# A change to a kernel

A Trainium2 kernel in raw Bass. Each change is traced through the code before it is run; then its result is given, and at the end why.

## The inputs

From the reference program:

~~~python
D_MODEL = 2048
BATCH = 1
SEQ = 256
DEPTH = 1
RET_HEADS = 4
RET_QK_DIM = 64
RET_V_DIM = 128
RET_WIDTH = RET_HEADS * RET_V_DIM
RET_CHUNK = 128
RET_COLS = 2 * RET_HEADS * RET_QK_DIM + 2 * RET_WIDTH
RWKV_HEADS = 8
RWKV_HEAD_DIM = 64
RWKV_WIDTH = RWKV_HEADS * RWKV_HEAD_DIM
RWKV_DECAY_RANK = 96
RWKV_A_RANK = 96
RWKV_GATE_RANK = 256
RWKV_GN_EPS = 64e-5
RWKV_COLS = 3 * RWKV_WIDTH + RWKV_DECAY_RANK + RWKV_A_RANK + RWKV_GATE_RANK
MOBA_HEADS = 8
MOBA_HEAD_DIM = 128
MOBA_WIDTH = MOBA_HEADS * MOBA_HEAD_DIM
MOBA_BLOCK = 256
MOBA_TOPK = 3
MOBA_Q_CHUNK = 32
MOBA_COLS = 3 * MOBA_WIDTH
NEG_INF = -1e30
MIX_WIDTH = RET_WIDTH + RWKV_WIDTH + MOBA_WIDTH
IN_COLS = RET_COLS + RWKV_COLS + MOBA_COLS
D_FF = 5632
CONV_WIDTH = 3
NORM_EPS = 1e-6
D_MIX = D_MODEL
D_FOURIER = D_MIX // 2
N_FOURIER_GROUPS = 4
FOURIER_GROUP = D_FOURIER // N_FOURIER_GROUPS
D_MLSTM = D_MIX - D_FOURIER
N_MLSTM_HEADS = 4
HEAD_V = D_MLSTM // N_MLSTM_HEADS
HEAD_QK = HEAD_V // 2
def setup_inputs(seed=0):
    out = dict(first_inputs(seed))
    for name, value in second_inputs(seed + 1).items():
        if name != "x":
            out[name + "_2"] = value
    return out
def setup_inputs(seed=0):
    import zlib
    import numpy as np
    out = dict(_drawn_inputs(seed))
    spreads = {}
    factors = {'rwkv_w_up': 8.0,
     'rwkv_a0': 8.0,
     'rwkv_k_k': 8.0,
     'rwkv_k_a': 8.0,
     'rwkv_ln_w': 8.0,
     'rwkv_ln_b': 8.0,
     'ffn_conv_b': 8.0,
     'norm_mix': 3.687,
     'norm_ffn': 3.528,
     'norm1_w_2': 8.0,
     'mlstm_norm_w_2': 28.191,
     'norm2_w_2': 8.0,
     'b_conv_2': 8.0,
     'norm_f_w_2': 7.708}
    for name, (base, spread) in spreads.items():
        noise = np.random.default_rng([zlib.crc32(name.encode()), seed]).standard_normal(out[name].shape)
        drawn = base * np.exp(spread * noise) if base else spread * noise
        out[name] = __import__('jax').numpy.asarray(drawn.astype(out[name].dtype))
    for name, factor in factors.items():
        out[name] = (out[name] * factor).astype(out[name].dtype)
    return out
~~~

## The kernel

This version passes the check below. Parts that the changes do not touch are left out, as marked.

~~~python
from contextlib import ExitStack, contextmanager
import numpy as np
import concourse.bass as bass
from concourse import mybir
F32 = mybir.dt.float32
F32R = mybir.dt.float32r
ALU = mybir.AluOpType
ACT = mybir.ActivationFunctionType
AX_X = mybir.AxisListType.X
P = 128
S = 256
D = 2048
KT = D // P
DFF = 5632
NFF = DFF // 512
SLAB = 1024
RING = 4
# ... lines 18 to 26 left out
DOWN_HALF = NFF * 4
B2 = B1_DOWN + 2 * DOWN_HALF
# ... lines 29 to 40 left out
NCOLS = _at
# ... lines 42 to 49 left out
N_KEPT = TABS["id64"][0] + TABS["id64"][1]
# ... lines 51 to 64 left out
    at = {}
# ... lines 66 to 71 left out
def rows_made(u):
# ... lines 73 to 77 left out
    at = {}
    for u, spot in zip(range(*units), spots):
# ... lines 80 to 91 left out
def tables():
    t = np.zeros((P, NTABS), np.float32)
    def put(name, a):
        at, n = TABS[name]
        t[:, at:at + n] = np.asarray(a, np.float64).reshape(P, n)
    i = np.arange(P)
    row, col = i[:, None], i[None, :]
# ... lines 99 to 125 left out
        self.n, self.i, self.per, self.last = {}, None, {}, None
    def up(self, sem):
        self.n[sem] = self.n.get(sem, 0) + 1
        v = self.n[sem]
        self.last = (sem, v if self.i is None else v + self.per.get(sem, 0) * self.i)
        return sem, 1
    @contextmanager
    def loop(self, eng, count, per):
        before = dict(self.n)
# ... lines 135 to 137 left out
        for sem in set(self.n) | set(per):
# ... lines 139 to 141 left out
        self.i, self.per, self.last = None, {}, None
class Semaphores:
    def __init__(self, nc, ctx):
        def new(name):
            return ctx.enter_context(nc.semaphore(name))
# ... lines 147 to 149 left out
        self.step = new("step")
# ... lines 151 to 176 left out
        self.f_abs = new("f_abs")
# ... lines 178 to 187 left out
        self.gates = new("gates")
# ... lines 189 to 194 left out
        self.gt_ready = new("gt_ready")
# ... lines 196 to 253 left out
        self.rows_made = new("rows_made")
# ... lines 255 to 264 left out
        self.slab_used = new("slab_used")
# ... lines 266 to 271 left out
        self.turned = new("turned")
        self.turned_out = new("turned_out")
        self.tx = new("tx")
        self.u_done = new("u_done")
        self.u_out = new("u_out")
        self.u_ready = new("u_ready")
        self.val_tap = new("val_tap")
# ... lines 279 to 284 stand in the diff
        self.y_full = new("y_full")
        self.y_gated = new("y_gated")
        self.y_out = new("y_out")
        self.y_ready = new("y_ready")
        self.yc = new("yc")
        self.yc_sq = new("yc_sq")
def build(nc, wstream, adastream, x_in, cols_in, conv_in, tabs_in, rw_in, wg_in, out):
    ctx = ExitStack()
    with ctx:
        sem = Semaphores(nc, ctx)
# ... lines 295 to 298 left out
        def sb(name, shape, dt=F32, offset=None):
            size = (int(np.prod(shape[1:])) * 4 + 31) // 32 * 32
            if offset is None:
                offset = base + used[0]
                used[0] += size
                assert used[0] <= total - 64, (name, used[0], total)
            t = nc.alloc_sbuf_tensor_at(name, shape, dt, offset=offset)
            return t, offset
        raw, _ = sb("raw", [P, RING, SLAB])
        whi, _ = sb("whi", [P, RING, SLAB], F32R)
        wlo, _ = sb("wlo", [P, RING, SLAB], F32R)
        hi_h, _ = sb("hi_h", [P, KT * S + 128], F32R)
        lo_h, _ = sb("lo_h", [P, KT * S + 128], F32R)
        hhi, mhi = (hi_h[:, a:a + KT * S].rearrange("p (k s) -> p k s", s=S) for a in (0, 32))
        hlo, mlo = (lo_h[:, a:a + KT * S].rearrange("p (k s) -> p k s", s=S) for a in (0, 32))
        gshi, gs_at = sb("gshi", [P, 2, 4, S], F32R)
        gslo, _ = sb("gslo", [P, 2, 4, S], F32R)
        ada_raw, _ = sb("ada_raw", [P, 2, 2048])
        acc, _ = sb("acc", [P, 2, 2, 256])
        cols, _ = sb("cols", [P, NCOLS])
        conv, _ = sb("conv", [P, 2, NFF, 32])
        modc, _ = sb("modc", [P, 192])
        cact, _ = sb("cact", [P, 32])
        tabs, _ = sb("tabs", [P, N_KEPT])
        colA, _ = sb("colA", [P, 16])
        mu1, _ = sb("mu1", [P, 20])
        cw, _ = sb("cw", [P, 32])
        small, _ = sb("small", [P, 256])
        rstd, _ = sb("rstd", [P, S])
        stat, _ = sb("stat", [P, 8])
# ... lines 329 to 335 stand in the diff
        bank = [psum[:, b, :] for b in range(8)]
        def tab(name):
            a, n = TABS[name]
            return tabs[:, a:a + n]
        def col(name, i, n=1):
            return cols[:, COLS[name] + i:COLS[name] + i + n]
        ident, ones, blk64 = tab("ident"), tab("ones"), tab("blk64")
        def page(i):
            if i < 15:
                return arena[:, i, :]
            if i < 19:
                return xT[:, 4 * (i - 15):4 * (i - 14), :].rearrange("p a s -> p (a s)")
            return gsf[:, i - 19, :]
# ... lines 349 to 354 left out
        def start_place(k, s):
            if k == 0:
                return ada_raw[:, s, :]
            return arena[:, 4 * k - 4 + 2 * s:4 * k - 2 + 2 * s, :].rearrange("p a n -> p (a n)")
# ... lines 359 to 380 left out
        scores = arena[:, 11:13, :].rearrange("p a n -> p (a n)")[:, 0:1536].rearrange("p (h n) -> p h n", n=384)
# ... lines 382 to 384 left out
        MOBA = [(7, 8, 9, 14), (10, 1, 5, 2)]
        MIXED1 = [13, 15, 14, 2]
        def rows(h):
            return slice(64 * h, 64 * h + 64)
        def pe_mix1(pe, st, mm, part, spot):
            def group(g, k0=0, k1=GS, kks=(0, 1)):
                assert st["slabs"] == g * GS + k0, (st["slabs"], g, k0)
                st["slabs"] = g * GS + k1 if kks[-1] == 1 else g * GS + k0
                part(g * GS, pair_of(g), k0, k1, "tok" if g in (G_TV, G_MV0, G_MV1) else None, None, kks)
# ... lines 394 to 396 left out
            def fill(n):
                for _ in range(n):
# ... lines 399 to 405 left out
            spot()
# ... lines 407 to 601 left out
            def moba_scores(n):
                q, k, _, _ = MOBA[n]
# ... lines 604 to 652 left out
        def act_mix1(act, copy, fn, his):
# ... lines 654 to 695 left out
            for n in range(8):
# ... lines 697 to 701 left out
                copy(halves(7 + n // 2)[:, n % 2, :], bank[(6, 4, 5)[n % 3]]).then_inc(sem.turned_out, 1)
            ahead = [G_TV * GS + 3]
# ... lines 704 to 706 left out
            for t in range(4):
# ... lines 708 to 711 left out
                for l in range(1, 6):
                    act.wait_ge(sem.u_done, 5 * t + l)
                    copy(UM, bank[4].rearrange("p (m t) -> p m t", t=P)).then_inc(sem.u_out, 1)
                    upto(f + 2 + l)
                act.wait_ge(sem.tx, t + 1)
                copy(WZ, bank[4].rearrange("p (m t) -> p m t", t=P), scale=-1.0).then_inc(sem.wz, 1)
                upto(f + 8)
                act.wait_ge(sem.qy, t + 1)
                copy(tiles(15)[:, t, :], bank[5][:, S:2 * S]).then_inc(sem.y_out, 1)
# ... lines 721 to 751 left out
            def moba_turned(n, h):
                act.wait_ge(sem.mo_turned, 4 * n + h + 1)
                copy(scores[:, h, :], bank[(6, 4, 5, 6)[h]][:, 0:384]).then_inc(sem.mo_pt, 1)
            def moba_out(n):
                act.wait_ge(sem.mo_values, n + 1)
                copy(page(MOBA[n][3]), flat(2)).then_inc(sem.mo_out, 1)
            def mixed_hi(k):
                act.wait_ge(*((sem.ret_out, 1), (sem.rw_out, 1), (sem.mo_out, 1), (sem.mo_out, 2))[k])
                copy(mhi[:, 4 * k:4 * k + 4, :], tiles(MIXED1[k])).then_inc(sem.mix_hi, 1)
# ... lines 761 to 782 left out
        def dve_mix1(dve, at, st, tt, ts, stt, unit_rows):
            V = nc.vector
            ts(mu1[:, 0:16], col("mu", 0, 16), -1.0, 1.0, ALU.mult, ALU.add).then_inc(*at.up(sem.step))
            ts(mu1[:, 16:20], col("k_a", 0, 4), -1.0, 1.0, ALU.mult, ALU.add).then_inc(*at.up(sem.mu1_ready))
            for e, g in enumerate(LEAVING):
# ... lines 788 to 790 left out
                for j in range(4):
                    c = 4 * g + j
                    t = tiles(g)[:, j, :]
                    stt(t[:, 1:S], pair(pair_of(g))[:, j, 0:S - 1], col("mu", c), t[:, 1:S], ALU.mult, ALU.add).then_inc(*at.up(sem.rw_mixed if j == 3 else sem.step))
            unit_rows()
            V.memset(page(12), 1.0).then_inc(*at.up(sem.step))
            one = at.last
            for j in range(4):
                ts(tiles(10)[:, j, :], tiles(1)[:, j, :], col("k_k", j), None, ALU.mult).then_inc(*at.up(sem.kk0 if j == 3 else sem.step))
            dve.wait_ge(*one)
            V.memset(page(12).rearrange("p (c s) -> p c s", s=64)[:, :, 0:1], 0.0).then_inc(*at.up(sem.step))
            dve.wait_ge(sem.lora_out, 1)
            ts(page(4), page(4), -EXP_HALF, None, ALU.mult).then_inc(*at.up(sem.step))
            dve.wait_ge(*at.last)
            V.tensor_tensor_scan(page(7), page(12), page(4), 0.0, ALU.mult, ALU.add).then_inc(*at.up(sem.cl))
            dve.wait_ge(*at.last)
            tt(page(4), page(7), page(4), ALU.subtract).then_inc(*at.up(sem.clx))
            unit_rows()
            dve.wait_ge(sem.lora_out, 2)
            for j in range(4):
                ts(tiles(12)[:, j, :], tiles(5)[:, j, :], col("k_a", j), mu1[:, 16 + j:17 + j], ALU.mult, ALU.add).then_inc(*at.up(sem.step))
# ... lines 812 to 816 left out
            for j in range(4):
                ts(tiles(13)[:, j, :], tiles(13)[:, j, :], col("r_k", j), None, ALU.mult).then_inc(*at.up(sem.rk_ready if j == 3 else sem.step))
            dve.wait_ge(sem.kk_sum, 1)
            ts(page(11), flat(2), 1e-24, None, ALU.max).then_inc(*at.up(sem.kk_ms))
# ... lines 821 to 825 left out
            V.reciprocal(page(11), page(11)).then_inc(*at.up(sem.step))
# ... lines 827 to 844 left out
            for t in range(4):
# ... lines 846 to 855 left out
                V.tensor_copy(XM[:, :, 64:128], bank[5][:, 0:S].rearrange("p (m v) -> p m v", v=64)).then_inc(*at.up(sem.step))
# ... lines 857 to 860 left out
                tt(TT, eye, MT, ALU.subtract).then_inc(*at.up(sem.step))
                dve.wait_ge(sem.mt_turned, t + 1)
                tt(TM, eye, bank[6].rearrange("p (m t) -> p m t", t=P), ALU.subtract).then_inc(*at.up(sem.t_ready))
                dve.wait_ge(*at.last)
                tt(MT, L1T, level(1), ALU.mult).then_inc(*at.up(sem.mt))
                for l in range(1, 6):
# ... lines 867 to 872 left out
                    if l < 5:
                        tt(TM, TM, bank[5].rearrange("p (m t) -> p m t", t=P), ALU.subtract).then_inc(*at.up(sem.step))
                    tt(TT, TT, bank[6].rearrange("p (m t) -> p m t", t=P), ALU.subtract).then_inc(*at.up(sem.t_ready))
# ... lines 876 to 878 left out
                for cc in range(2):
                    tt(FT[:, t, cc::2, :], bank[(6, 4)[cc]][:, 0:P].rearrange("p (b j) -> p b j", j=64),
                       tab("id64").unsqueeze(1).broadcast_to([P, 2, 64]), ALU.add).then_inc(*at.up(sem.f_out if cc else sem.step))
            pcv = pc[:].rearrange("p (t c) -> p t c", c=4)
            def decayed(c, src):
                tt(mstate[:, c % 2, :, :], src, pcv[:, :, c:c + 1].broadcast_to([P, 4, 64]), ALU.mult).then_inc(*at.up(sem.m_ready))
# ... lines 885 to 902 left out
            stt(page(15), flat(2), -1.0 / 64, page(15), ALU.mult, ALU.add).then_inc(*at.up(sem.yc))
            dve.wait_ge(sem.gn_var, 1)
            ts(page(4), flat(2), 1.0 / 64, 64e-5, ALU.mult, ALU.add).then_inc(*at.up(sem.gn_ms))
# ... lines 906 to 912 left out
            V.reciprocal(page(4), page(4)).then_inc(*at.up(sem.step))
# ... lines 914 to 916 left out
            ts(page(0), flat(2), 1.0 / P, EPS, ALU.mult, ALU.add).then_inc(*at.up(sem.ret_ms))
            def moba_bias(n):
                for h in range(4):
# ... lines 920 to 922 left out
                    stt(mscores[:, h, 0:P], alibi[:, P:S], slope, o[:, 0:P], ALU.mult, ALU.add).then_inc(*at.up(sem.step))
                    stt(mscores[:, h, P:P + S], alibi, slope, o[:, P:P + S], ALU.mult, ALU.add).then_inc(*at.up(sem.mo_biased))
                dve.wait_ge(*at.last)
                V.tensor_reduce(small[:, 0:4], mscores[:, :, 0:P], AX_X, ALU.max).then_inc(*at.up(sem.step))
                V.tensor_reduce(small[:, 4:8], mscores[:, :, P:P + S], AX_X, ALU.max).then_inc(*at.up(sem.step))
                dve.wait_ge(*at.last)
                ts(small[:, 0:8], small[:, 0:8], -1.0, None, ALU.mult).then_inc(*at.up(sem.mo_max))
            def moba_norm(n):
                dve.wait_ge(sem.mo_exp, n + 1)
                V.reciprocal(small[:, 8:16], small[:, 8:16]).then_inc(*at.up(sem.step))
                dve.wait_ge(*at.last)
                for h in range(4):
                    for ib in range(2):
                        s = mscores[:, h, P * ib:P + S * ib]
                        c = 8 + 4 * ib + h
                        ts(s, s, small[:, c:c + 1], None, ALU.mult).then_inc(*at.up(sem.mo_p if h == 3 and ib else sem.step))
# ... lines 939 to 942 left out
            for j in range(4):
                y = tiles(15)[:, j, :]
                ts(y, y, col("ln_w", j), col("ln_b", j), ALU.mult, ALU.add).then_inc(*at.up(sem.step))
# ... lines 946 to 952 left out
            V.reciprocal(page(0), page(0)).then_inc(*at.up(sem.step))
# ... lines 954 to 963 left out
            for k, pg in enumerate(MIXED1):
                dve.wait_ge(sem.mix_hi, k + 1)
                tt(mlo[:, 4 * k:4 * k + 4, :], tiles(pg), mhi[:, 4 * k:4 * k + 4, :].bitcast(F32),
                   ALU.subtract).then_inc(*at.up(sem.mix_split))
                if k == 0:
                    unit_rows()
        MQ, MK, MV, MU, MG, MY, MF = 0, 1, (2, 3), (4, 5), (6, 7), (8, 9), (10, 11)
        ORDER2 = ("q", "k", "v0", "u0", "v1", "u1", "g0", "g1")
        KEPT2 = {"q": MQ, "k": MK, "v0": MV[0], "v1": MV[1], "u0": MU[0], "u1": MU[1], "g0": MG[0], "g1": MG[1]}
# ... lines 973 to 984 stand in the diff
        pf0, pf1 = page(21)[:, 0:256], page(21)[:, 256:384]
        pb0, pb1 = page(21)[:, 384:512], page(21)[:, 512:768]
        PARTS = ((pf0, 0, slice(0, S), 0), (pf1, 1, slice(P, S), 0), (pb1, 1, slice(0, S), 1), (pb0, 0, slice(0, P), 1))
        inv = page(22)[:, 0:512]
# ... lines 989 to 995 stand in the diff
                if s == 3:
                    st["free"][g % 2] = (sem.kept, 10 + g)
                st["slabs"] = GS * g + 2 * s + 2
                if st["slabs"] in SPOTS2:
                    spot()
            halves_done = [3 * 2 * GS]
            def advance(n):
                for _ in range(n):
                    g, k = divmod(halves_done[0], 2 * GS)
                    part(B2 + g * GS, g % 2, k // 2, k // 2 + 1, "tok" if ORDER2[g][0] in "vu" else None, None, (k % 2,))
                    halves_done[0] += 1
                    st["slabs"] = halves_done[0] // 2
                    if k == 2 * GS - 1:
                        st["free"][g % 2] = (sem.kept, 10 + g)
                        spot()
            def head_scores(h):
# ... lines 1012 to 1020 left out
                for bk, row in ((5, row_m), (6, row_s)):
                    for d in range(2):
                        r = 32 * d + h
                        ins = mm(bank[bk][:, d * S:(d + 1) * S], ident[BOTH, r:r + 1].broadcast_to([64, P]), row[BOTH, :],
# ... lines 1025 to 1033 left out
            def head_values(h):
# ... lines 1035 to 1037 left out
                for t in range(2):
                    ch = slice((h % 2) * S + t * P, (h % 2) * S + (t + 1) * P)
# ... lines 1040 to 1049 left out
            def fourier_tokens(n):
# ... lines 1051 to 1055 left out
                for dt in range(2):
                    for tb in range(2):
                        c = (n % 2) * S + dt * P
                        ins = mm(bank[(4, 5)[dt]], halves(MU[n // 2])[:, tb, c:c + P], dft[:, tb, :], tb == 0, tb == 1)
                        if tb:
# ... lines 1061 to 1064 left out
                for o in range(2):
                    for dt in range(2):
                        for cs in range(2):
                            ins = mm(bank[6][:, o * S:(o + 1) * S], dft[:, dt, cs * S + o * P:cs * S + (o + 1) * P],
                               a[:, dt, cs * S:(cs + 1) * S], o == 0 and dt == 0 and cs == 0, dt == 1 and cs == 1)
                            if o and dt and cs:
                                ins.then_inc(sem.dft_done, 1)
# ... lines 1072 to 1096 stand in the diff
            pe.wait_ge(sem.rows_out, 1)
            for tb in range(2):
                ins = mm(bank[5][:, tb * 64:(tb + 1) * 64], row_c[BOTH, tb * P:(tb + 1) * P], ident[BOTH, 0:64],
                   tb == 0, True)
                if tb:
                    ins.then_inc(sem.ccol, 1)
# ... lines 1103 to 1139 left out
            spot()
        def act_mix2(act, copy, fn, his):
            def kept(name):
                g = ORDER2.index(name)
                act.wait_ge(sem.slab_used, B2 + (g + 1) * GS)
                f, scale = (ACT.Sigmoid, 1.0) if name[0] == "g" else (ACT.Copy, P ** -0.5 if name == "q" else 1.0)
                nc.scalar.activation(page(KEPT2[name]), flat(g % 2), f, scale=scale).then_inc(sem.kept, 1)
            def ahead(g, s, n=2):
                n0 = B2 + g * GS + 2 * s + 3
                his(n0, n0 + n)
# ... lines 1150 to 1164 left out
            def fourier_a(n):
                for dt in range(2):
                    act.wait_ge(sem.dft_done, 3 * n + dt + 1)
                    a = halves(12)[:, dt, :]
                    copy(a[:, 0:S], bank[4 + dt][:, 0:S])
                    copy(a[:, S:2 * S], bank[4 + dt][:, S:2 * S], scale=-1.0).then_inc(sem.dft_out, 1)
# ... lines 1171 to 1179 stand in the diff
            act.wait_ge(sem.f_abs, 1)
            fn(f_abs, f_abs, ACT.Exp).then_inc(sem.f_exp, 1)
            act.wait_ge(sem.f_exp, 1)
            fn(f_abs, f_abs, ACT.Ln, bias=1.0).then_inc(sem.f_ln, 1)
            for s in range(1, 4):
                ahead(1, s)
            kept("k")
            for s in range(4):
                ahead(2, s)
            kept("v0")
            def upto(f):
                his(0, B2 + 3 * GS + f // 2 + 4)
# ... lines 1192 to 1222 left out
            kept("g1")
            def mixed_hi(k):
                act.wait_ge(*((sem.dft_out, 6 * k + 6) if k < 2 else (sem.y_gated, k - 1)))
                copy(mhi[:, 4 * k:4 * k + 4, :], tiles(MIXED2[k])).then_inc(sem.mix_hi, 1)
            mixed_hi(0)
            fourier_y(3)
            for k in range(1, 4):
# ... lines 1230 to 1258 stand in the diff
            tt(row_c[FWD], gi[FWD], row_b[FWD], ALU.subtract).then_inc(*at.up(sem.step))
            dve.wait_ge(*at.last)
            tt(row_c[BWD], gi[BWD], row_b[BWD], ALU.add).then_inc(*at.up(sem.rows_out))
            dve.wait_ge(*at.last)
            V.tensor_tensor_scan(row_m[FWD], zero, row_c[FWD], -3e38, ALU.add, ALU.max).then_inc(*at.up(sem.step))
            V.tensor_copy(row_m[BWD], row_c[BWD]).then_inc(*at.up(sem.step))
# ... lines 1265 to 1269 left out
            stt(row_s[FWD], row_b[FWD], -1.0, row_m[FWD], ALU.mult, ALU.subtract).then_inc(*at.up(sem.step))
            tt(row_s[BWD], row_b[BWD], row_m[BWD], ALU.subtract).then_inc(*at.up(sem.step))
            dve.wait_ge(*at.last)
            ts(row_m[BOTH], row_m[BOTH], -1.0, None, ALU.mult).then_inc(*at.up(sem.rows_out))
            dve.wait_ge(sem.ccol, 1)
            V.tensor_copy(ccol.rearrange("p b (d x) -> p b d x", d=2),
# ... lines 1276 to 1280 left out
            def head(h, s):
                if s == 0:
# ... lines 1283 to 1285 left out
                    V.tensor_copy(pf0[:, P:S], m[:, P:S]).then_inc(*at.up(sem.step))
# ... lines 1287 to 1292 left out
                if s == 1:
                    dve.wait_ge(sem.den_made, h + 1)
                    dve.wait_ge(sem.floor_made, h + 1)
                    stt(inv, bank[5], -1.0, floor_, ALU.mult, ALU.max).then_inc(*at.up(sem.step))
# ... lines 1297 to 1299 left out
                    V.reciprocal(inv, inv).then_inc(*at.up(sem.step))
# ... lines 1301 to 1306 left out
                if s == 3:
                    dve.wait_ge(sem.hsum, h + 1)
                    ts(hrms, bank[5][:, 0:S], 1.0 / S, EPS, ALU.mult, ALU.add).then_inc(*at.up(sem.hms))
                    dve.wait_ge(sem.hsd, h + 1)
                    V.reciprocal(hrms, hrms).then_inc(*at.up(sem.step))
                    dve.wait_ge(*at.last)
                    for t in range(2):
                        stt(tiles(MY[h // 2])[:, 2 * (h % 2) + t, :], bank[4][:, t * S:(t + 1) * S],
                            col("mlstm_norm", 2 * h + t), hrms, ALU.mult, ALU.mult).then_inc(*at.up(sem.m_out if t else sem.step))
            def mixed_lo(k):
                dve.wait_ge(sem.mix_hi, 4 + k + 1)
                tt(mlo[:, 4 * k:4 * k + 4, :], tiles(MIXED2[k]), mhi[:, 4 * k:4 * k + 4, :].bitcast(F32),
                   ALU.subtract).then_inc(*at.up(sem.mix_split))
# ... lines 1320 to 1340 left out
        def _(sp):
# ... lines 1342 to 1353 left out
            def ada(s, per=0, i=0):
                u = st["unit"]
                m = 2 * u + s + 2 * per * i
                if s and by_pe(u - 1):
                    sp.wait_ge(sem.ada_rows, rows_made(u - 1))
# ... lines 1359 to 1440 left out
            sp.wait_ge(sem.slab_used, B2)
# ... lines 1442 to 1445 left out
            sp.dma_start(small[:], wg_in).then_inc(sem.tables2_landed, 16)
# ... lines 1447 to 1457 left out
        def _(pool):
            def stretch(n0, n1, step):
                with pool.Fori(0, (n1 - n0) // RING) as i:
                    for q in range(0, RING, step):
                        pool.wait_ge(sem.hi_ready, n0 + q + 1 + RING * i)
                        nc.gpsimd.tensor_tensor(wlo[:, q, :], raw[:, q, :], whi[:, q, :].bitcast(F32),
                                                     ALU.subtract).then_inc(sem.lo_ready, 1)
# ... lines 1465 to 1467 left out
        def _(act):
            def copy(out_, in_, scale=1.0):
                return nc.scalar.activation(out_, in_, ACT.Copy, scale=scale)
            def fn(out_, in_, f, **kw):
                return nc.scalar.activation(out_, in_, f, **kw)
            def hi(n, per=0, i=0):
# ... lines 1474 to 1477 left out
                if n >= RING:
                    act.wait_ge(sem.slab_used, n - RING + 1 + per * i)
                copy(whi[:, q, :], raw[:, q, :]).then_inc(sem.hi_ready, 1)
# ... lines 1481 to 1518 left out
            def gs_hi(n0, b, kk):
                kc = kk % NFF
                act.wait_ge(sem.g_made, NFF * b + (kk % NFF + 1 if kk < NFF else NFF))
                if kk >= 2:
                    act.wait_ge(sem.slab_used, n0 + 4 * (kk - 1))
                copy(gshi[:, kk % 2, :, :], gT[:, 4 * kc:4 * kc + 4, :]).then_inc(sem.gs_hi, 1)
# ... lines 1525 to 1603 left out
            for i in range(GS):
                act.wait_ge(sem.u_ready, i + 1)
                copy(hhi[:, 2 * i:2 * i + 2, :], start_u(i)).then_inc(sem.h_hi, 1)
# ... lines 1607 to 1618 left out
        def _(pe):
            st = {"free": {0: None, 1: None}, "finished": 0}
            def mm(o, lhsT, rhs, start, stop=True):
                return nc.tensor.matmul(o, lhsT, rhs, start=start, stop=stop, skip_group_check=True)
            def product(o, lh, ll, rh, rl, start, stop):
                mm(o, lh, rh, start, False)
                mm(o, ll, rh, False, False)
                return mm(o, lh, rl, False, stop)
# ... lines 1627 to 1629 left out
            def slab(n, p, rh, rl, first, last, per=0, i=0, kks=(0, 1)):
                ready(n, per, i)
                q = n % RING
                for kk in kks:
                    for j in range(4):
# ... lines 1635 to 1637 left out
                        if kk == 1 and j == 3:
                            ins.then_inc(sem.slab_used, 1)
            def slab_tok(n, p, k, first, last, kks=(0, 1)):
                ready(n)
                q = n % RING
                for kk in kks:
                    w = slice(kk * 512, (kk + 1) * 512)
                    for tb in range(2):
# ... lines 1646 to 1650 left out
                        if kk == 1 and tb == 1:
                            ins.then_inc(sem.slab_used, 1)
            def slab_down(n, p, rh, rl, first, last, per=0, i=0, final=False):
# ... lines 1654 to 1656 left out
                for kk, tb in sorted(steps, key=lambda s: s[1]) if final else steps:
# ... lines 1658 to 1663 left out
                    if kk == 1 and tb == 1:
                        ins.then_inc(sem.slab_used, 1)
# ... lines 1666 to 1682 left out
            def ada_half(u, s, place, rows):
                for k in range(8):
                    kt = 8 * s + k
# ... lines 1686 to 1690 left out
            def spot():
# ... lines 1692 to 1703 left out
            def part(n0, p, k0, k1, form=None, h_at=None, kks=(0, 1), h=(hhi, hlo)):
# ... lines 1705 to 1754 left out
            def up(n0, b, h0, segments):
                done = 0
                gb = NFF * b
                def body(t, i, per, units):
                    for half in range(2):
                        p = 1 - half
                        free = (sem.free_val, sem.free_gate)[half]
                        if i is None and t == 0:
                            pe.wait_ge(*st["free"][p])
                        else:
                            pe.wait_ge(free, gb + t + (0 if i is None else i))
                        for k in range(GS):
                            if units == 1 and half == 1 and k == 2:
                                finish(0, per, 0 if i is None else i)
                            if i is None and t == 0 and half == 0:
                                pe.wait_ge(sem.h_ready, h0 + k + 1)
                            slab(n0 + 2 * GS * t + half * GS + k, p, mhi[:, 2 * k:2 * k + 2, :],
                                 mlo[:, 2 * k:2 * k + 2, :], k == 0, k == GS - 1, 2 * GS * per, 0 if i is None else i)
                        if units == 2:
                            finish(0, units * per, 0 if i is None else i)
                for turns, units in segments:
                    if done == 0:
                        body(0, None, 0, units)
                        done, turns = 1, turns - 1
                    before = st["finished"]
                    with pe.Fori(0, turns) as i:
                        body(done, i, 1, units)
                    st["finished"] = before + units * turns
                    done += turns
            def down(n0, b, N, x0, units):
# ... lines 1785 to 1797 left out
                def turn(pg, p, tbs=(0, 1)):
                    for tb in tbs:
                        for j in range(4):
                            ins = nc.tensor.transpose(pair(p)[:, j, tb * P:(tb + 1) * P],
                                                      halves(pg)[:, tb, j * P:(j + 1) * P], ident)
                            if tb and j == 3:
# ... lines 1804 to 1840 left out
                for tb in range(2):
                    pe.wait_ge(sem.down_out, 5 * b + 4 + tb)
                    turn(12, 2, (tb,))
# ... lines 1844 to 1862 left out
            for n, (g, i) in enumerate(TOGETHER):
# ... lines 1864 to 1869 left out
                    start_sums(i + 1)
                slab(n, pair_of(g), hhi[:, 2 * i:2 * i + 2, :], hlo[:, 2 * i:2 * i + 2, :], i == 0, i == GS - 1)
            st.update(unit=MIX_UNITS1[0], units=MIX_UNITS1, spots=SPOTS1, slabs=3 * GS, after_taken={MIX_UNITS1[0]: 8})
            pe_mix1(pe, st, mm, part, spot)
            output(B1_OUT, MIX1, 1, 0, (sem.mix_split, 0, 2))
            up(B1_UP, 0, 8, [(NFF, 2)])
# ... lines 1876 to 1882 stand in the diff
        @block.vector
        def _(dve):
            at = Count()
            V = nc.vector
            st = {"unit": 0}
            def tt(o, a, b, op_):
                return V.tensor_tensor(o, a, b, op_)
            def ts(o, a, s1, s2, op0, op1=ALU.bypass):
                if s2 is None:
                    return V.tensor_scalar(o, a, s1, None, op0)
                return V.tensor_scalar(o, a, s1, s2, op0, op1)
            def stt(o, a, s, b, op0, op1):
                return V.scalar_tensor_tensor(out=o, in0=a, scalar=s, in1=b, op0=op0, op1=op1)
            def modulation(u, static=True, per=0, i=0):
                dve.wait_ge(sem.ada_sum, u + 1 + per * i)
                s = bass.ds(2 * u + 2 * per * i, 2) if per else slice(2 * u, 2 * u + 2)
                b = bass.ds(COLS["bada"] + 2 * u + 2 * per * i, 2) if per else \
                    slice(COLS["bada"] + 2 * u, COLS["bada"] + 2 * u + 2)
                tt(modc[:, s], ffn_sums, cols[:, b], ALU.add).then_inc(*at.up(sem.step))
            def rows(u, b=0):
                dve.wait_ge(sem.ada_rows, rows_made(u))
                if u > 1:
                    dve.wait_ge(sem.ada_sum, u - (u < START_UNITS))
                V.tensor_copy(acc[:, b, 0, :], bank[6 + u % 2 if u < START_UNITS else 7][:, 0:256]
                              ).then_inc(*at.up(sem.acc_ready))
            def taken(u0, u1):
                tt(modc[:, 2 * u0:2 * u1], bank[7][:, sums_at + 2 * u0:sums_at + 2 * u1],
                   col("bada", 2 * u0, 2 * (u1 - u0)), ALU.add).then_inc(*at.up(sem.sums_taken))
            def sums_of(i):
                return bank[7][:, i * 256:(i + 1) * 256]
            def products(kts, src, base, c0, used_at=None):
                marks = st["marks"]
                for kt in kts:
                    w = src[:, (kt - base) * 256:(kt - base + 1) * 256]
                    o = sums_of(kt % 2)
                    c = cact[:, c0 + kt:c0 + kt + 1]
                    signal = sem.ada_used if kt == used_at else sem.step
                    if kt < 2:
                        dve.wait_ge(*marks[kt])
                        ts(o, w, c, None, ALU.mult).then_inc(*at.up(signal))
                    else:
                        dve.wait_ge(*marks[kt % 2])
                        stt(acc[:, 0, 1, :] if kt == KT - 1 else o, w, c, o, ALU.mult, ALU.add).then_inc(*at.up(signal))
                    marks[kt % 2] = at.last
# ... lines 1927 to 1947 left out
            def unit_rows():
                u = st["spot"]
                st["spot"] += 1
                if u > st["unit"]:
                    rows(u - 1)
            def norm0():
                dve.wait_ge(sem.sq_used, 4)
                ts(rstd[:], bank[0][:, 0:S], 1.0 / D, EPS, ALU.mult, ALU.add).then_inc(*at.up(sem.ms_ready))
                dve.wait_ge(sem.sd_ready, 1)
                V.reciprocal(rstd[:], rstd[:]).then_inc(*at.up(sem.step))
                dve.wait_ge(*at.last)
            def norm(N):
                n = 2 if N == 2 else 1
                dve.wait_ge(sem.sq_used, 4 * (NORMS[N] + 1))
                V.tensor_copy(ms_part[:, 0:n * S], bank[6][:, 0:n * S]).then_inc(*at.up(sem.norm_dve))
                dve.wait_ge(sem.norm_pe, 2 * NORMS[N] - 1)
                if N == 2:
                    ts(stat[:, 2:4], bank[6][:, 0:2], 1.0 / D, EPS, ALU.mult, ALU.add).then_inc(*at.up(sem.step))
                    dve.wait_ge(*at.last)
                    ts(stat[:, 4:6], stat[:, 2:4], EPS, None, ALU.mult).then_inc(*at.up(sem.step))
                    dve.wait_ge(*at.last)
                    stt(stat[:, 0:2], bank[6][:, 2:4], 1.0 / D, stat[:, 4:6], ALU.mult, ALU.add).then_inc(*at.up(sem.ms_ready))
                else:
                    ts(stat[:, 0:2], bank[6][:, 0:2], 1.0 / D, EPS, ALU.mult, ALU.add).then_inc(*at.up(sem.ms_ready))
                dve.wait_ge(sem.sd_ready, NORMS[N] + 1)
                V.reciprocal(stat[:, 0:2 * n], stat[:, 0:2 * n]).then_inc(*at.up(sem.norm_dve))
                dve.wait_ge(sem.norm_pe, 2 * NORMS[N])
            def modulated(N, h0, gain, u0, up_at=None):
                shift, scale = u0, u0 + 16
                stt(colA[:], modc[:, scale:scale + 16], 1.0, col(gain, 0, 16), ALU.add, ALU.mult).then_inc(*at.up(sem.step))
                if N == 2:
                    dve.wait_ge(*at.last)
                    tt(colA[:], colA[:], col("norm_final", 0, 16), ALU.mult).then_inc(*at.up(sem.step))
# ... lines 1981 to 1985 left out
                def low(i):
                    dve.wait_ge(sem.h_hi, h0 + i + 1)
                    for j in range(2):
                        c = 2 * i + j
                        stt(lo_[:, c, :], norm_u(i)[:, j, :], modc[:, shift + c:shift + c + 1],
                            hi_[:, c, :].bitcast(F32), ALU.add, ALU.subtract).then_inc(*at.up(sem.h_ready if j else sem.step))
# ... lines 1992 to 2016 left out
            def lo2(n, per=0, i=0):
# ... lines 2018 to 2021 left out
                tt(wlo[:, q, :], raw[:, q, :], whi[:, q, :].bitcast(F32), ALU.subtract).then_inc(*at.up(sem.lo2_ready))
# ... lines 2023 to 2028 left out
            def gs_lo(b, kk, per=0, i=0):
# ... lines 2030 to 2032 left out
                tt(gslo[:, kk % 2, :, :], src, gshi[:, kk % 2, :, :].bitcast(F32), ALU.subtract).then_inc(*at.up(sem.gs_lo))
            def ffn(n0, b, segments):
                done = 0
                for turns, units, own in segments:
                    u0 = st["unit"]
                    first, last = done == 0, done == NFF - 1
                    with at.loop(dve, turns, {sem.lo2_ready: GS - first, sem.gs_lo: 2 * last, sem.cw_ready: 1, sem.free_val: 1, sem.free_gate: 1,
# ... lines 2040 to 2042 left out
                        for half in range(2):
# ... lines 2044 to 2079 left out
                            for j in range(4):
# ... lines 2081 to 2083 left out
                                stt(t[:, j, o], u[:, j, f], cw[:, c + 2:c + 3], t[:, j, o], ALU.mult, ALU.add).then_inc(*at.up((sem.free_val, sem.free_gate)[half] if j == 3 else sem.step))
# ... lines 2085 to 2133 left out
            tt(gain2[:], col("norm_final", 0, 16), col("norm_final", 0, 16), ALU.mult).then_inc(*at.up(sem.step))
            V.memset(bank[6][:, 0:256], 0.0).then_inc(*at.up(sem.step))
            V.memset(bank[7], 0.0).then_inc(*at.up(sem.psum_zero))
# ... lines 2137 to 2139 left out
            for i in range(GS):
# ... lines 2141 to 2147 left out
                tt(u, xT[:, two, :], rstd[:].unsqueeze(1).broadcast_to([P, 2, S]), ALU.mult).then_inc(*at.up(sem.step))
# ... lines 2149 to 2154 left out
                stt(colA[:, two], modc[:, scale], 1.0, col("norm_mix", 2 * i, 2), ALU.add, ALU.mult).then_inc(*at.up(sem.step))
# ... lines 2156 to 2269 left out
~~~

## The check

Each version is built for the chip and then run in the instruction-level simulator with its race detector on. The run must end, and the outputs must be finite and agree with the reference within bounds. A version can fail by a data race, a semaphore race, a deadlock, NaN or inf, wrong values, a read of memory that it has not written, or a refusal by the build. The simulator fills memory that was never written with NaN and refuses most reads of bytes that still belong to an earlier tile. The race detector takes semaphore waits and drains, with what follows from them, as order. Queue order serves between TensorE's matmuls and transposes, except in the row-tile case below; on another engine it does not order a compute instruction's write after an earlier compute instruction's read, whatever the distance. It also counts as data races, when nothing orders them, two engines on one PSUM bank and 32-partition quadrant, reads included; two matmuls from different row tiles of one tiling mode into one bank and quadrant; and two Pool instructions in which different Q7 cores both read or both write the same 16 partitions, the cores being counted from each operand's start partition. A wait on an engine's compute instruction covers its earlier compute instructions. Most reads of SBUF or PSUM bytes last written under another tensor's name are refused, padding included.

## Change 1, to the kernel above

~~~diff
--- before.py
+++ after.py
@@ -279,6 +279,7 @@
         self.wg_hi = new("wg_hi")
         self.wg_ready = new("wg_ready")
         self.wz = new("wz")
+        self.wz0 = new("wz0")
         self.x_landed = new("x_landed")
         self.x_made = new("x_made")
         self.x_ready = new("x_ready")
@@ -329,7 +330,8 @@
         gain2, _ = sb("gain2", [P, 16])
         pc, _ = sb("pc", [P, 16])
         xT, _ = sb("xT", [P, KT, S])
-        arena, _ = sb("arena", [P, 15, 1024])
+        arena, arena_at = sb("arena", [P, 15, 1024])
+        wgs, _ = sb("wgs", [P, 2, KT, P], F32R, offset=arena_at + 4 * 4096)
         gT = arena[:, 0:11, :].rearrange("p a (b s) -> p (a b) s", s=S)
         gsf, _ = sb("gs_pages", [P, 4, 1024], F32, offset=gs_at)
         psum = ctx.enter_context(nc.psum_tensor("psum", [P, 8, 512], F32))
@@ -973,12 +975,15 @@
         MIXED2 = (MF[0], MF[1], MY[0], MY[1])
         def kept2(name):
             return 9 + ORDER2.index(name) + 1
-        wg_hi, wg_lo = gslo[:, 0, 0, :], gslo[:, 0, 1, :]
+        def gate_columns(part):
+            return wgs[:, part].rearrange("p k (g r) -> p k g r", r=32)[:, :, :, 0:4]
+        wg_in4 = small[:].rearrange("p (k g h) -> p k g h", g=4, h=4)
         dft = halves(19)
-        gate_tok = page(22)[:, 0:256].rearrange("p (k b c) -> p k b c", k=2, b=2)
-        gate_in = page(22)[:, 512:544].rearrange("p (b c) -> p b c", c=16)
-        f_min = page(22)[:, 544:560].rearrange("p (b c) -> p b c", c=8)
-        f_abs = page(22)[:, 560:576].rearrange("p (b c) -> p b c", c=8)
+        gate_bias = stat[:, 6:7]
+        gate_one = page(22)[:, 768:784]
+        FORGET = slice(64, 128)
+        gate_in = page(22)[:, 0:256]
+        f_min, f_abs = page(22)[FORGET, 256:512], page(22)[FORGET, 512:768]
         row_c, row_m, row_b, row_s = (tiles(14)[:, k, :] for k in range(4))
         FWD, BWD, BOTH = slice(0, 32), slice(32, 64), slice(0, 64)
         ccol = pc[:].rearrange("p (b r) -> p b r", r=8)
@@ -989,7 +994,7 @@
         floor_ = page(22)[:, 512:1024]
         hsq, hrms = page(13)[:, 0:512], page(13)[:, 512:768]
         mask_f, mask_b = page(20)[:, S:2 * S], page(20)[:, 0:S]
-        def pe_mix2(pe, st, mm, part, spot):
+        def pe_mix2(pe, st, mm, product, part, spot):
             def slot(g, s):
                 part(B2 + g * GS, g % 2, 2 * s, 2 * s + 2, "tok" if ORDER2[g][0] in "vu" else None,
                      (sem.h_ready, 16, 1) if g == 0 else None)
@@ -1072,25 +1077,14 @@
             for s in range(4):
                 slot(0, s)
             pe.wait_ge(sem.wg_ready, 1)
-            for tb in range(2):
-                o = bank[5][:, tb * 16:(tb + 1) * 16]
-                t = slice(tb * P, (tb + 1) * P)
-                for kt in range(KT):
-                    w = slice(kt * 16, kt * 16 + 16)
-                    mm(o, hhi[:, kt, t], wg_hi[:, w], tb == 0 and kt == 0, False)
-                    mm(o, hlo[:, kt, t], wg_hi[:, w], False, False)
-                    ins = mm(o, hhi[:, kt, t], wg_lo[:, w], False, kt == KT - 1)
-                    if tb and kt == KT - 1:
-                        ins.then_inc(sem.gates, 1)
+            for kt in range(KT):
+                ins = product(bank[5][:, 0:S], wgs[:, 0, kt, :], wgs[:, 1, kt, :], hhi[:, kt, :], hlo[:, kt, :],
+                              kt == 0, kt == KT - 1)
+            ins.then_inc(sem.gates, 1)
             slot(1, 0)
             slot(1, 1)
             pe.wait_ge(sem.gt_ready, 1)
-            for k in range(2):
-                for tb in range(2):
-                    ins = mm(bank[4][BOTH, k * S + tb * P:k * S + (tb + 1) * P], gate_tok[:, k, tb, :], ident,
-                       k == 0 and tb == 0, True)
-                    if k and tb:
-                        ins.then_inc(sem.rows_made, 1)
+            mm(bank[4][BOTH, 0:S], ident[FORGET, FORGET], f_min, True).then_inc(sem.rows_made, 1)
             slot(1, 2)
             slot(1, 3)
             slot(2, 0)
@@ -1171,9 +1165,11 @@
             def fourier_y(n):
                 act.wait_ge(sem.dft_done, 3 * n + 3)
                 copy(halves(MF[n // 2])[:, n % 2, :], bank[6]).then_inc(sem.dft_out, 1)
+            ahead(0, 0)
             act.wait_ge(sem.tables2_landed, 48)
-            copy(wg_hi, small[:]).then_inc(sem.wg_hi, 1)
-            for s in range(4):
+            act.wait_ge(sem.wz0, 1)
+            copy(gate_columns(0), wg_in4).then_inc(sem.wg_hi, 1)
+            for s in range(1, 4):
                 ahead(0, s)
             kept("q")
             ahead(1, 0)
@@ -1230,29 +1226,31 @@
                 mixed_hi(k)
         def dve_mix2(dve, at, st, tt, ts, stt, unit_rows, scaled):
             V = nc.vector
-            dve.wait_ge(sem.wg_hi, 1)
-            tt(wg_lo, small[:], wg_hi.bitcast(F32), ALU.subtract).then_inc(*at.up(sem.wg_ready))
-            V.memset(page(22)[:, 0:256], 0.0).then_inc(*at.up(sem.step))
             V.memset(page(21)[:, 512:768], 1.0).then_inc(*at.up(sem.step))
             V.memset(page(21)[:, 768:1024], 0.0).then_inc(*at.up(sem.step))
+            dve.wait_ge(sem.slab_used, B2)
+            V.memset(wgs[:].bitcast(F32), 0.0).then_inc(*at.up(sem.wz0))
+            zeroed = at.last
+            tt(gate_one.rearrange("p (g h) -> p g h", h=4), ident.rearrange("p (g r) -> p g r", r=32)[:, :, 0:4],
+               col("bgates", 0, 16).rearrange("p (g h) -> p g h", h=4), ALU.mult).then_inc(*at.up(sem.step))
+            dve.wait_ge(*at.last)
+            V.tensor_reduce(gate_bias, gate_one, AX_X, ALU.add).then_inc(*at.up(sem.step))
+            dve.wait_ge(*zeroed)
+            dve.wait_ge(sem.wg_hi, 1)
+            tt(gate_columns(1), wg_in4, gate_columns(0).bitcast(F32), ALU.subtract).then_inc(*at.up(sem.wg_ready))
             unit_rows()
             one, zero = page(21)[BOTH, 512:768], page(21)[FWD, 768:1024]
             dve.wait_ge(sem.gates, 1)
-            tt(gate_in, bank[5][:, 0:32].rearrange("p (b c) -> p b c", c=16),
-               col("bgates", 0, 16).unsqueeze(1).broadcast_to([P, 2, 16]), ALU.add).then_inc(*at.up(sem.step))
-            dve.wait_ge(*at.last)
-            ts(f_min, gate_in[:, :, 8:16], 0.0, None, ALU.min).then_inc(*at.up(sem.step))
-            V.tensor_copy(gate_tok[:, 0].rearrange("p b (d x) -> p b d x", d=2)[:, :, :, 0:4],
-                               gate_in[:, :, 0:8].rearrange("p b (d x) -> p b d x", d=2)).then_inc(*at.up(sem.step))
-            dve.wait_ge(*at.last)
-            stt(f_abs, f_min, 2.0, gate_in[:, :, 8:16], ALU.mult, ALU.subtract).then_inc(*at.up(sem.f_abs))
+            ts(gate_in, bank[5][:, 0:S], gate_bias, None, ALU.add).then_inc(*at.up(sem.step))
+            dve.wait_ge(*at.last)
+            ts(f_min, gate_in[FORGET], 0.0, None, ALU.min).then_inc(*at.up(sem.step))
+            dve.wait_ge(*at.last)
+            stt(f_abs, f_min, 2.0, gate_in[FORGET], ALU.mult, ALU.subtract).then_inc(*at.up(sem.f_abs))
             dve.wait_ge(sem.f_ln, 1)
-            tt(gate_tok[:, 1].rearrange("p b (d x) -> p b d x", d=2)[:, :, :, 0:4],
-               f_min.rearrange("p b (d x) -> p b d x", d=2), f_abs.rearrange("p b (d x) -> p b d x", d=2),
-               ALU.subtract).then_inc(*at.up(sem.gt_ready))
+            tt(f_min, f_min, f_abs, ALU.subtract).then_inc(*at.up(sem.gt_ready))
             unit_rows()
             dve.wait_ge(sem.rows_made, 1)
-            gi, gf = bank[4][:, 0:S], bank[4][:, S:2 * S]
+            gi, gf = gate_in, bank[4][:, 0:S]
             V.tensor_tensor_scan(row_b[BOTH], one, gf[BOTH], 0.0, ALU.mult, ALU.add).then_inc(*at.up(sem.step))
             dve.wait_ge(*at.last)
             tt(row_b[BWD], row_b[BWD], gf[BWD], ALU.subtract).then_inc(*at.up(sem.step))
@@ -1876,7 +1874,7 @@
             down(B1_DOWN, 0, 2, 4, True)
             st["free"] = {0: (sem.x_ready, 8), 1: (sem.x_ready, 8)}
             st.update(unit=MIX_UNITS2[0], units=MIX_UNITS2, spots=SPOTS2, slabs=0, after_taken={MIX_UNITS2[0]: 10})
-            pe_mix2(pe, st, mm, part, spot)
+            pe_mix2(pe, st, mm, product, part, spot)
             output(B2_OUT, MIX2, 4, 12, (sem.mix_split, 4, 2))
             up(B2_UP, 1, 24, [(8, 1), (3, 0)])
             down(B2_DOWN, 1, 5, 16, False)
~~~

### Trace

1. Hunks in order.
   - Semaphore `wz0` is added.
   - `wgs` is `[P, 2, 16, 128]` F32R, placed at `arena_at + 4 * 4096`. That is 16384 bytes per partition, exactly arena pages 4 to 7.
   - `wg_hi`/`wg_lo` in gslo go. `gate_columns`, `wg_in4`, `gate_bias = stat[:, 6:7]`, `gate_one`, and new `gate_in`, `f_min`, `f_abs` places in page 22 appear.
   - PE: the gates product now writes `bank[5][:, 0:S]` with gates on partitions. The four token transposes become one matmul into `bank[4][BOTH, 0:S]`.
   - ACT: `ahead(0, 0)` moves in front of the weight copy, and a wait on `wz0` is added.
   - DVE: the page 21 memsets move first, then the `wgs` memset, the bias, the low part, and the gate arithmetic by rows.
   - `product` is passed into `pe_mix2`.

2. Does `wgs` fit inside arena? It spans offsets 16384 to 32768 of 61440 bytes. `sb` with an offset leaves `used` alone, so no space is added. `gs_pages` is already overlaid in this way.

3. Who last touched pages 4 to 7 before the memset? `gT` covers pages 0 to 10. ACT reads it in `gs_hi`, and DVE reads it in the `gs_lo` subtraction. DVE's own reads do not order its later write. The line `dve.wait_ge(sem.slab_used, B2)` is met only when the last down slab has run. PE consumes gshi and gslo there, so it needs both reads finished. The waits themselves are in left-out lines, but those matmuls need them. The FFN accesses are therefore ordered before `V.memset(wgs[:].bitcast(F32), 0.0)`.

4. Could `norm_u(i)` live in pages 4 to 7? `low` reads it on DVE with `h_hi` waits, and no printed DVE wait follows those reads. Its definition is left out, so this stays open and is carried as risk.

5. Are the `wgs` bytes all written under that name before PE reads them?
   - The memset covers all 4096 elements and raises `wz0` to 1.
   - ACT waits for that and for `tables2_landed` 48, writes `gate_columns(0)`, and raises `wg_hi`.
   - DVE waits `*zeroed` and `wg_hi`, writes `gate_columns(1)`, and raises `wg_ready`. PE waits for it.
   - Every write and read is chained.

6. When does arena take the bytes back? `kept("u0")` writes page 4 after `slab_used` reaches B2+4·GS. PE issues those slabs behind the gates product, and matmuls complete in order. Pages 5, 6 and 7 (u1, g0, g1) are later still, and each is written whole before use.

7. Does the ACT move deadlock? `ahead(0, 0)` calls `his(B2+3, B2+5)`, and the slabs need `slab_used` B2 and B2+1. The second needs only slab B2 on PE. The gates product waits after `slot(0, 3)`, so slab B2 does not hang on `wg_ready`. DVE's memset needs `slab_used` B2 alone. The chain then runs ACT copy, DVE low part, PE gates. `unit_rows` still follows `wg_ready`, as before, and no cycle forms in the printed lines.

8. The page 21 memsets no longer sit behind `wg_hi`. Do they race PE's reads of `gslo[:, 0]`? The norm ahead of mix 2 makes DVE wait for `norm_pe` and `h_hi`. PE raises `norm_pe` after the down matmuls, and a wait on a later PE instruction covers the earlier ones. That the `norm`/`modulated` calls precede `dve_mix2` is in left-out lines, but `h_ready` for slab B2 requires that work. The same order covers `gate_one` in page 22.

9. Layout of the columns. `wg_in4` splits 16 columns as g·4+h, and these land at column 32g+h. The old code took 0:8 as input gates by direction and 8:16 as forget gates. Hence rows 0 to 3 are forward input, 32 to 35 backward input, 64 to 67 forward forget, and 96 to 99 backward forget. `FORGET` 64:128 moved onto `BOTH` gives FWD and BWD as before.

10. Product shapes: lhsT `wgs[:, 0, kt, :]` is 128×128 and rhs `hhi[:, kt, :]` is 128×256. At kt=0 start is true; at kt=7 both flags are false; at kt=15 stop is true. The output is 256 fp32 in bank 5, inside one bank. The three terms are hi·hi, lo·hi and hi·lo, the same three as before.

11. Bias: `gate_one` at row r holds ident[r, 32g+h]·bgates[4g+h]. The sum over 16 is the bias on row 32g+h and zero on other rows. A wait on `at.last` stands between multiply and reduce. Is `gate_bias` visible to the add? The reduce precedes the `wg_ready` instruction, PE waits for that, and DVE then waits for `gates`. This closes transitively. Printed uses of `stat` stop at column 6.

12. Gate arithmetic: `gate_in`, wait, `f_min`, wait, `f_abs`, then ACT Exp and Ln, then `f_ln`. The in-place `tt(f_min, f_min, f_abs)` follows `f_ln`, which covers the earlier read of `f_min`. Operands start at partition 64 in both inputs, so no quadrant mismatch arises.

13. The one-hot matmul: lhsT `ident[FORGET, FORGET]` is the 64×64 identity with K on partitions 64 to 127, and so is `f_min`. The output is partitions 0 to 63, row tile 64, column tile 0. The Trainium skill's TensorE page takes the row tile from the operand start and the column tile from the output start, so this is legal. Another row tile in bank 4 at once? DVE waits `rows_made`, and PE waits `rows_out` before the head work.

14. Unused rows: they were zero. Now x=0 gives -ln 2 per token in the forget rows, at most about -177 after the scan. Do they leak? Head rows are picked by one-hot ident columns, a finite number times zero. `row_c` is turned by an identity, so its rows stay separate columns. Nothing overflows.

15. `gi = gate_in` is now SBUF, read at partitions 0 and 32 with `row_b` at the same starts. It sits in `inv`, whose first write waits for `den_made`, well after `rows_out`. `floor_` overlaps `f_abs` and `gate_one`, and both are read before `gt_ready`.

16. Operand forms: `gate_columns` has free dims 16, 4, 4 with steps 128, 32, 1, and the outer two merge into 64 by 32. The memset writes F32 where the matmul reads F32R. Zero is exact in either, though the Trainium skill does not say whether the build demands a rounding producer. The Ln bias of 1.0 on partitions 64 to 127 is likewise not covered.

17. Weighing: no printed access is unordered, and values match the old gate path. The riskiest new access is the `wgs` memset over pages 4 to 7, closed for the FFN by `dve.wait_ge(sem.slab_used, B2)`. Residual risks are the unseen home of `norm_u` (race) and a build rule on F32 bytes read as F32R. The forecast is a pass.

Verdict before the run: it passes the check (chance of passing: 77 in 100).

### Result

The version passed the check. It also gave the right result on a Trainium2 chip.

## Why change 1 passed

A near version read memory that it had not written, or went out of bounds:

~~~text
RuntimeError: Attempt to read data for sbuf tensor wgs_73 (id: 30) accessed memory that's potentially conflicting with
  - arena_72 (line 306, 
~~~

From that version to this one:

~~~diff
--- before.py
+++ after.py
@@ -1230,5 +1230,5 @@
             V.memset(page(21)[:, 768:1024], 0.0).then_inc(*at.up(sem.step))
             dve.wait_ge(sem.slab_used, B2)
-            V.memset(arena[:, 4:8, :], 0.0).then_inc(*at.up(sem.wz0))
+            V.memset(wgs[:].bitcast(F32), 0.0).then_inc(*at.up(sem.wz0))
             zeroed = at.last
             tt(gate_one.rearrange("p (g h) -> p g h", h=4), ident.rearrange("p (g r) -> p g r", r=32)[:, :, 0:4],
~~~

The place where it could most easily have broken is the zero fill of the new weight buffer. `wgs` lies over `arena` pages 4 to 7, at `offset=arena_at + 4 * 4096`. The gate copy and the low part write only the 16 columns per `k` that `gate_columns` picks, while PE reads all 128 columns in `wgs[:, 0, kt, :]` and `wgs[:, 1, kt, :]`. The other 112 columns therefore come from the memset alone.

`V.memset(wgs[:].bitcast(F32), 0.0)` writes them under the name that PE reads. The near version wrote the same bytes with `V.memset(arena[:, 4:8, :], 0.0)`. Its message refuses a read of `wgs_73` as conflicting with `arena_72`. The reading instruction is not named; likely it is the first gates matmul. The deciding rule is the check's: most reads of SBUF or PSUM bytes last written under another tensor's name are refused, and this read is one of them. The message shows it at work, and the memset line is the only difference.

Order is held by `dve.wait_ge(sem.slab_used, B2)` before the memset, `act.wait_ge(sem.wz0, 1)` before the high part, `dve.wait_ge(sem.wg_hi, 1)` before the low part, and `pe.wait_ge(sem.wg_ready, 1)` before the product.

The trace in hindsight. The forecast was right. Step 5 decided it: it asked whether the bytes are "all written under that name before PE reads them" and followed memset, copy, low part and product. The closing step named the same memset but spoke only of its order, not its name.

Steps 3, 4, 7 and 8 leaned on left-out lines: the waits of `gs_lo`, the home of `norm_u`, the body of `his`, and the call order before `dve_mix2`. The pass settles the doubts of steps 4 and 16 for the check: no race on pages 4 to 7, and the build accepts the F32 zeros read as F32R. The right result on the chip shows no harm from either there.

To carry over. When a new tensor is laid over an old one and only partly filled, check that every byte read under the new name, zero padding included, was last written under that name, and that a wait covers the old tensor's readers before the fill.
